# A change to a kernel

A Trainium2 kernel in raw Bass. Each change is traced through the code before it is run; then its result is given, and at the end why.

## The inputs

From the reference program:

~~~python
D_MODEL = 1024
BATCH = 1
SEQ = 256
DEPTH = 2
GRID_W = 64
CTX_LEN = 256
D_MIX = D_MODEL
HEAD_DIM = 64
CONV_CH = D_MIX // 4
CONV_K = 3
ATT_HEADS = D_MIX // 2 // HEAD_DIM
ATT_KV_HEADS = 2
ATT_GROUP = ATT_HEADS // ATT_KV_HEADS
WINDOW = 128
BLOCK = 128
GLA_HEADS = D_MIX // 4 // HEAD_DIM
GLA_DK = HEAD_DIM
GLA_DV = HEAD_DIM
GLA_RANK = 16
GLA_NORMALIZER = 16.0
GLA_CHUNK = 32
D_FF = ((8 * D_MODEL + 3 * 256 - 1) // (3 * 256)) * 256
N_MOD = 6
ROPE_BASE = 10000.0
EPS = 1e-6
COL_SIZES = (CONV_CH, CONV_CH, CONV_CH,
             ATT_HEADS * HEAD_DIM, ATT_KV_HEADS * HEAD_DIM, ATT_KV_HEADS * HEAD_DIM,
             GLA_HEADS * GLA_DK, GLA_HEADS * GLA_DK, GLA_HEADS * GLA_DV, GLA_HEADS * GLA_DV,
             2 * GLA_RANK)
N_IN = sum(COL_SIZES)
COL_SPLITS = tuple(int(v) for v in np.cumsum(COL_SIZES)[:-1])
N_MEM = 256
MLSTM_HEADS = 4
MLSTM_HEAD_DIM = D_MODEL // 16
MLSTM_WIDTH = MLSTM_HEADS * MLSTM_HEAD_DIM
MLSTM_CHUNK = 64
MLSTM_CONV = 4
def setup_inputs(seed=0):
    out = dict(first_inputs(seed))
    for name, value in second_inputs(seed + 1).items():
        if name != "x":
            out[name + "_2"] = value
    return out
def setup_inputs(seed=0):
    import zlib
    import numpy as np
    out = dict(_drawn_inputs(seed))
    spreads = {}
    factors = {'attn_sink': 3.886,
     'gla_norm_g': 3.989,
     'mlstm_b_i_2': 51.435,
     'conf_ln_b_2': 3.094,
     'norm_xattn_w_2': 3.54,
     'norm_final_w_2': 8.481,
     'mlstm_norm_w_2': 3.621}
    for name, (base, spread) in spreads.items():
        noise = np.random.default_rng([zlib.crc32(name.encode()), seed]).standard_normal(out[name].shape)
        drawn = base * np.exp(spread * noise) if base else spread * noise
        out[name] = __import__('jax').numpy.asarray(drawn.astype(out[name].dtype))
    for name, factor in factors.items():
        out[name] = (out[name] * factor).astype(out[name].dtype)
    return out
~~~

## The kernel

This version passes the check below. Parts that the changes do not touch are left out, as marked.

~~~python
from contextlib import ExitStack
import numpy as np
import concourse.bass as bass
from concourse import mybir
F32 = mybir.dt.float32
F32R = mybir.dt.float32r
U8 = mybir.dt.uint8
ALU = mybir.AluOpType
ACT = mybir.ActivationFunctionType
AX = mybir.AxisListType
P = 128
D = 1024
KT = D // P
# ... lines 14 to 16 left out
DEPTH = 2
FF = 2816
FT = FF // P
HD = 64
N_EXP = 8
PIECE = 2048
SLOTS = 6
SPLITS = 3
AHEAD = 2
FFN_PIECES = FT + 2 * FT // 4
MOD_PIECES = 6 * D // 256
EARLY = 8
NEG = -1.0e30
# ... lines 30 to 34 left out
    for layer in range(DEPTH):
# ... lines 36 to 38 left out
    for layer in range(DEPTH):
# ... lines 40 to 49 left out
for _name, _w in (("mean", P), ("pair", 2), ("ident", P), ("head_mean", P), ("tri", P), ("tri_r", P), ("ones", P),
                  ("strict", P), ("rot", P), ("iota", P), ("masks", 7 * P), ("cos", T), ("sin", T)):
    CONST[_name] = (N_CONST, N_CONST + _w)
# ... lines 53 to 62 stand in the diff
    return at[s] if s < len(at) else s - len(at) + len(kinds)
def build(nc, A, y_out):
    with ExitStack() as ctx:
# ... lines 66 to 79 left out
        Z = sb("Z", [P, FT * 2 * T])
        Zr = sb("Zr", [P, FT * 2 * T], F32R, over="Z")
# ... lines 82 to 93 left out
        rows_a = sb("rows_a", [P, 16, 256], over="a_hi")
# ... lines 95 to 97 left out
        psum = ctx.enter_context(nc.psum_tensor("psum", [P, 8, 512], F32))
        bank = [psum[:, i, :] for i in range(8)]
# ... lines 100 to 105 left out
        def v(name, layer=0, lo=0, hi=None):
# ... lines 107 to 109 left out
        def sem(name):
            if name not in sems:
                sems[name] = ctx.enter_context(nc.semaphore(name))
            return sems[name]
        def await_next(e, name, n=1):
            k = seen[e.engine, name] = seen.get((e.engine, name), 0) + n
            e.wait_ge(sem(name), k)
        def base(e, name):
            return seen.get((e.engine, name), 0)
# ... lines 119 to 131 left out
        stream = {"n": 0, "s": 0, "release": False}
        splits, wanted = {}, {}
        LOOP = 2 * FFN_PIECES
        def piece_slot(pe, it=0):
            n, s = stream["n"], stream["s"]
            stream["n"] += 1
            stream["s"] += 1
            pe.wait_ge(sem("piece_split"), s + 1 + it * LOOP)
            return ring_hi[:, s % SPLITS, :], ring_lo[:, n % SLOTS, :]
# ... lines 141 to 145 left out
        def split_ahead(e, who, more=1, it=0, upto=None):
            wanted[who] = wanted.get(who, AHEAD) + more
            end = wanted[who] if upto is None else min(wanted[who], upto)
            for s in range(splits.get(who, 0), end):
                n = split_place(s)
                raw, hi, lo = ring[:, n % SLOTS, :], ring_hi[:, s % SPLITS, :], ring_lo[:, n % SLOTS, :]
                if who == "act":
                    e.wait_ge(sem(f"piece_in_{n % SLOTS}"), 16 * (n // SLOTS + 1) + it * (16 * LOOP // SLOTS))
                    if s >= SPLITS:
                        e.wait_ge(sem("piece_used"), split_place(s - SPLITS) + 1 + it * LOOP)
                    e.activation(hi, raw, ACT.Copy).then_inc(sem("piece_rounded"), 1)
                else:
                    e.wait_ge(sem("piece_rounded"), s + 1 + it * LOOP)
                    e.tensor_tensor(lo, raw, hi.bitcast(F32), ALU.subtract).then_inc(sem("piece_split"), 1)
            splits[who] = end
        def mm(pe, *args, last_of=None, **kw):
            ins = pe.matmul(*args, **kw)
            if last_of:
                ins.then_inc(sem(last_of), 1)
            elif stream["release"]:
                ins.then_inc(sem("piece_used"), 1)
                stream["release"] = False
            return ins
# ... lines 169 to 196 left out
        def take_products(e, me, groups, who=None, between=lambda g: None, upto=None):
            for g, (_, rows_, n, evs, held) in enumerate(groups):
                if held == "new":
                    split_ahead(e, me, upto=upto)
                if whose(g, who) != me:
                    between(g)
                    continue
                await_next(e, f"product_in_{me}")
                for ev in evs:
                    if ev[0] == "copy":
                        _, out, scale, a, b = ev
                        src = bank[g % 4][0:rows_, a:b]
                        if me == "act":
                            ins = e.activation(out, src, ACT.Copy, scale=scale)
                        elif scale == 1.0:
                            ins = e.tensor_copy(out, src)
                        else:
                            ins = e.tensor_scalar(out, src, scale, None, ALU.mult)
                    elif ev[0] == "sigmoid":
                        ins = e.activation(ev[1], bank[g % 4][:, 0:n], ACT.Sigmoid)
                    elif ev[0] == "gated":
                        _, out, gate, count = ev
                        e.wait_ge(sem("product_out_act"), count)
                        ins = e.tensor_tensor(out, bank[g % 4][:, 0:n], gate, ALU.mult)
                    else:
                        _, x, gain, a, b = ev
                        ins = e.scalar_tensor_tensor(x, bank[g % 4][0:rows_, a:b], gain, x, ALU.mult, ALU.add)
                ins.then_inc(sem(f"product_out_{me}"), 1)
                between(g)
# ... lines 226 to 238 left out
        def token_major(outs, first=0, lo=0, n=256, held="new"):
# ... lines 240 to 255 left out
        def act_norm(act, n0, n1, segments, split=True, squares=True):
# ... lines 257 to 270 left out
        def dve_norm(dve, n0, n1, segments, split=True):
# ... lines 272 to 295 left out
        THREE = ((0, 0), (0, 1), (1, 0))
# ... lines 297 to 299 left out
        def pe_ffn(pe, run, off=0, first=False):
            for f in range(FT):
                w = piece_slot(pe, )
                if f >= 2:
                    pe.wait_ge(sem("hidden_full"), run * FT + f - 1)
# ... lines 305 to 315 left out
            for q in range(2 * FT):
# ... lines 317 to 319 left out
                if half == 0:
                    pe.wait_ge(sem("hidden"), run * FT + f + 1)
# ... lines 322 to 330 left out
        def act_ffn(act, run):
            for f in range(FT + 1):
                if f < FT:
                    split_ahead(act, "act")
                    act.wait_ge(sem("up"), run * FT + f + 1)
                    if f >= 2:
                        act.wait_ge(sem("hidden_full"), run * FT + f - 1)
                    act.activation(mixT[:, f % 2, 0:T], bank[2 * (f % 2)][:, 0:T], ACT.Silu)\
                       .then_inc(sem("silu"), 1)
                if f >= 1:
                    act.wait_ge(sem("hidden_full"), run * FT + f)
# ... lines 342 to 344 left out
        def dve_ffn(dve, run, off, gains):
            for f in range(FT + 1):
                if f < FT:
                    split_ahead(dve, "dve")
                    dve.wait_ge(sem("silu"), run * FT + f + 1)
                    dve.tensor_tensor(hid(f, 1, Z), mixT[:, f % 2, 0:T], bank[2 * (f % 2) + 1][:, 0:T], ALU.mult)\
                       .then_inc(sem("hidden_full"), 1)
                if f >= 1:
                    dve.wait_ge(sem("hidden_rounded"), run * FT + f)
                    dve.tensor_tensor(hid(f - 1, 1), hid(f - 1, 1, Z), hid(f - 1, 0).bitcast(F32), ALU.subtract)\
                       .then_inc(sem("hidden"), 1)
            for j in range(FT // 2):
# ... lines 357 to 360 left out
                for q in range(4 * half, 4 * half + 4):
                    dve.wait_ge(sem("down"), run * 8 + q + 1)
# ... lines 363 to 367 left out
        def pe_attention(pe, units, between=lambda i: None):
# ... lines 369 to 404 left out
        def act_attention(act, units, between=lambda i: None):
# ... lines 406 to 438 left out
        def dve_attention(dve, units, between=lambda i: None):
# ... lines 440 to 487 left out
        def b1_groups(layer):
            n = 2 * T if layer == 0 else T
            zt = lambda i, b=n: Zt[:, i, 0:b]
            g = []
            for j, tiles in enumerate(((0, 1), (2, 3), (4, 5))):
                g += feature_major([zt(i) for i in tiles], 0, n)
            for tiles in ((6, 7), (8, 9)):
                g += feature_major([zt(i) for i in tiles], 0, n, HD ** -0.5)
            g += feature_major([zt(10, 2 * T)], 0, 2 * T)
            g += token_major([tok[:, t * 384:t * 384 + P] for t in range(4)], 0, P, P, "same")
            g += feature_major([zt(11), zt(12)], 0, n, HD ** -0.5)
            g += feature_major([zt(13, 2 * T), zt(14, 2 * T)], 0, 2 * T)
            g += token_major([tok[:, t * 384 + P:(t + 1) * 384] for t in range(4)])
            g += feature_major([zt(15), zt(16)], 0, n)
            g += feature_major([lrT(0), lrT(1)], 0, 2 * T, rows_=16)
            return g
# ... lines 504 to 506 left out
        def pe_mod_piece(pe, m):
            w = whole_slot(pe)
            if m >= 2:
                pe.wait_ge(sem("mod_rows"), m - 1)
            for k in range(KT):
                q = slice(k % 4 * 32, k % 4 * 32 + 32)
                mm(pe, bank[6 + m % 2][q, 0:256], c_mat[:, k, :], w[:, k * 256:(k + 1) * 256], start=k < 4, stop=k >= 4,
                   last_of="mod_sums" if k == KT - 1 else None)
            stream["release"] = True
        def act_mod_rows(act, m, first, rows_at):
            act.wait_ge(sem("mod_sums"), m + 1)
            act.activation(rows_at[:, m - first, :], bank[6 + m % 2][:, 0:256], ACT.Copy).then_inc(sem("mod_rows"), 1)
        def pe_mod_columns(pe, first, n, rows_at):
# ... lines 520 to 533 stand in the diff
            for i, name in ((0, "norm1"), (1, "norm2")):
                lo = 8 + 24 * i
                if 2 * p <= lo < 2 * (p + n):
                    ins = dve.scalar_tensor_tensor(a1[:, layer, i, :, :], modT[:, layer, lo:lo + 8, :], 1.0,
# ... lines 538 to 545 stand in the diff
            pe.wait_ge(sem("consts_in"), 16)
            for m in range(4):
                pe_mod_piece(pe, m)
            pe_norm(pe, 0, 2 * T)
            for m in range(4, EARLY):
                pe_mod_piece(pe, m)
            pe_mod_columns(pe, 0, EARLY, rows_a)
        def act_first(act):
# ... lines 554 to 557 left out
            act_mod_rows(act, 0, 0, rows_a)
            act_mod_rows(act, 1, 0, rows_a)
            act.wait_ge(sem("x_in"), 32)
            act_squares(act, 0, 2 * T)
            for m in range(2, EARLY):
                act_mod_rows(act, m, 0, rows_a)
# ... lines 564 to 587 stand in the diff
                     (lambda k, s=s: modT[:, layer, 24 * which + k, s:s + 1])) for s in range(n // T)]
            return segs
        U = Zt[:, 19:22, :].rearrange("p a b -> p (a b)")[:, 0:2 * 2 * 258].rearrange("p (c s n) -> p c s n", c=2, s=2)
        def pe_rope(pe, layer):
            for j in range(5):
                if j >= 4:
                    await_next(pe, "rotated_read")
# ... lines 595 to 602 stand in the diff
                await_next(dve, "rotated")
                z, t = Zt[:, 6 + j, 0:T], hT[:, j, 0:T]
# ... lines 605 to 621 left out
        def b1_units(layer):
            units = []
            for s in range(2 if layer == 0 else 1):
                for h in range(8):
                    g, t = divmod(h, 4)
                    r0 = g * HD
                    for q in range(TT):
                        tq = s * T + q * P
                        keys = (0, 2 * T) if s == 0 else (T, 2 * T)
                        nk = keys[1] - keys[0]
                        if s == 0:
                            mask = const("masks", 0, 512) if q == 1 else const("masks", 384, 896)
                        else:
                            mask = const("masks", 128, 384)
                        units.append(dict(apart=None,
                            scores=[(Zt[r0:r0 + HD, 6 + t, tq:tq + P], Zt[r0:r0 + HD, 10, keys[0]:keys[1]], nk)],
                            nk=nk, mask=mask, init=v("sink", layer, h, h + 1), sink=v("sink", layer, h, h + 1),
                            v=[tok[:, b * 384 + g * HD:b * 384 + (g + 1) * HD] for b in range(keys[0] // P, keys[1] // P)],
                            rows=((h % 2) * HD, (h % 2 + 1) * HD),
                            out=mixT[(h % 2) * HD:(h % 2 + 1) * HD, 2 + h // 2, tq:tq + P]))
            return units
# ... lines 643 to 655 left out
        def pe_gla_gates(pe, layer):
            for t in range(4):
                for d in range(2):
                    ps = bank[t][:, d * 256:(d + 1) * 256]
                    mm(pe, ps, lr_ones[0:17, d, t * P:(t + 1) * P], gate_w[:, layer, d, :], start=True, stop=True,
                       last_of="gates" if d == 1 else None)
            for half in range(2):
                await_next(pe, "log_gates")
                for d in range(2):
                    for c in range(2):
                        for t in (2 * half, 2 * half + 1):
                            mm(pe, bank[4 + 2 * d + c][:, t * P:(t + 1) * P],
                               gG[:, t, d * 256 + c * P:d * 256 + (c + 1) * P],
                               const("tri" if d == 0 else "tri_r"), start=True, stop=True,
                               last_of="decays" if t == 3 else None)
            phase_end(pe)
        def act_gla_gates(act, layer):
            for half in range(2):
                act_log_sigmoid(act, Z[:, 1024 * half:1024 * (half + 1)])
            for d in range(2):
                for c in range(2):
                    await_next(act, "decays")
                    link(act, act.activation(gB[d][:, c, :], bank[4 + 2 * d + c][:, :], ACT.Copy))
                    edge = slice(P - 1, 512, P) if d == 0 else slice(0, 512, P)
                    act.activation(gD[:, d, :, c], gB[d][:, c, edge], ACT.Exp)
            phase_end(act)
        def dve_gla_gates(dve, layer):
            halves = [(gG[:, 2 * i:2 * i + 2, :].rearrange("p t c -> p (t c)"), Z[:, 1024 * i:1024 * (i + 1)])
                      for i in range(2)]
            for half, (g, t_abs) in enumerate(halves):
                for t in (2 * half, 2 * half + 1):
# ... lines 687 to 696 left out
        def gla_level(l, buf, d, n):
            h = 1 << l
# ... lines 699 to 730 stand in the diff
            n = 2 * T if layer == 0 else T
            for i, (l, d) in enumerate(gla_steps()):
# ... lines 733 to 738 stand in the diff
            nt = n // P
# ... lines 740 to 753 left out
            def scaled(i):
# ... lines 755 to 760 left out
                if i >= 2:
                    dve.wait_ge(sem("grams"), gr + nt * i)
# ... lines 763 to 766 left out
            gr = base(dve, "grams")
            own = base(dve, "gram_read")
            decay(0)
            for t in range(nt):
# ... lines 771 to 774 left out
                ins.then_inc(sem("gram_read"), 1)
            for i, (l, d) in enumerate(steps):
# ... lines 777 to 780 left out
                for t in range(nt):
                    dve.wait_ge(sem("grams"), gr + nt * (i + 1) + t + 1)
                    dve.wait_ge(sem("gram_read"), own + nt * i + t + 1)
                    dve.copy_predicated(by_bank(t), mask, grams(t))\
# ... lines 785 to 790 stand in the diff
            await_next(pe, "queries_decayed")
            first = {t: True for t in outs}
            for d in range(2):
                for i, t in enumerate(ORDER[d]):
                    if i > 0 and t in outs:
                        await_next(pe, "state")
                        for c in range(2):
                            mm(pe, bank[t][:, c * P:(c + 1) * P], gS[:, d, c, :], gQ[:, d, t, c, :],
                               start=first[t] and c == 0, stop=False, skip_group_check=True,
                               last_of="state_used" if c == 1 else None)
                        first[t] = False
# ... lines 802 to 804 left out
                    if i < 3:
# ... lines 806 to 810 left out
                        for c in range(2):
# ... lines 812 to 821 stand in the diff
                       tok[:, t * 384 + P + h * HD:t * 384 + P + (h + 1) * HD], gA[:, t, h, :],
                       start=False, stop=True, skip_group_check=True, last_of="gla_sum" if h == 3 else None)
            phase_end(pe)
        def act_gla_out(act, layer):
# ... lines 826 to 831 left out
            for d in range(2):
                for i, t in enumerate(ORDER[d][:3]):
# ... lines 834 to 838 left out
                                             bias=gB[d][:, c, edge:edge + 1])
# ... lines 840 to 850 stand in the diff
            outs = (0, 1, 2, 3) if layer == 0 else (0, 1)
# ... lines 852 to 857 left out
            for d in range(2):
                for i, t in enumerate(ORDER[d][:3]):
# ... lines 860 to 865 left out
                    for c in range(2):
                        for r in range(2):
                            rr = slice(r * HD, (r + 1) * HD)
# ... lines 869 to 871 left out
                                                           ALU.mult, ALU.add)
# ... lines 873 to 880 stand in the diff
            return n, Z[:, 0:2 * n].rearrange("p (c n) -> p c n", c=2)
        def pe_gla_norm(pe, layer):
            for c in range(2):
                await_next(pe, "gla_squared")
                n = 2 * T if layer == 0 else T
                mm(pe, bank[4 + c][:, 0:n], const("head_mean"), gSq[:, c, 0:n], start=True, stop=True,
                   last_of="gla_mean_square")
# ... lines 888 to 959 left out
        def dve_convs(dve, layer):
            spread = len(B2_WHO) - 4
            def step(g):
# ... lines 963 to 968 left out
                if g == 3:
                    dve.wait_ge(sem("product_out_dve"), base(dve, "product_in_dve"))
# ... lines 971 to 1146 left out
        g_part = [a_hi[:, 4 * i:4 * i + 2, :].rearrange("p a b -> p (a b)") for i in range(2)]
# ... lines 1148 to 1193 left out
        def pe_router(pe):
# ... lines 1195 to 1202 left out
            for b, last in ((1, "tri"), (2, "ones")):
                mm(pe, bank[b][:, 0:N_EXP], const("ones"), RK[:, 0, :], start=True, stop=False)
                mm(pe, bank[b][:, 0:N_EXP], const(last), RK[:, 1, :], start=False, stop=True,
                   last_of="choice_counts" if b == 2 else None)
# ... lines 1207 to 1223 left out
        def pe_gather(pe, pre, r):
            pe.wait_ge(sem(pre + "_selected"), r + 1)
            for k in range(KT):
                for t in range(2):
                    mm(pe, bank[6 + k // 4][:, (k % 4) * P:(k % 4 + 1) * P], h_tok[:, t, k * P:(k + 1) * P],
                       select[:, t, :], start=t == 0, stop=t == 1,
                       last_of=pre + "_gathered" if k == KT - 1 and t == 1 else None)
# ... lines 1231 to 1246 left out
        def dve_gather(dve, pre, r):
            dve.wait_ge(sem(pre + "_slots_rounded"), r + 1)
            dve.tensor_tensor(g_part[1], psum[:, 6:8, :].rearrange("p a b -> p (a b)"), g_part[0].bitcast(F32),
                              ALU.subtract).then_inc(sem(pre + "_slots_split"), 1)
        def pe_expert(pe, pre, r, i, it):
# ... lines 1252 to 1261 left out
            pe.wait_ge(sem(pre + "_slots_split"), r + 1)
# ... lines 1263 to 1277 stand in the diff
                    pe_scatter(pe, pre, r, i)
            turn(PAIRS - 1)
            for q in range(2 * FT):
                half, f = divmod(q, FT)
                if q % 4 == 0:
                    w = piece_slot(pe, it=it)
                if half == 0 and f % 2 == 0:
                    pe.wait_ge(sem(pre + "_hidden"), r * PAIRS + f // 2 + 1)
                if f == 0:
                    pe.wait_ge(sem(pre + "_y_copied"), r * 2 + half + 1)
                for m, (wp, ap) in enumerate(THREE):
                    last = f == FT - 1 and m == 2
                    mm(pe, bank[4 + half], hid_e(f, ap), w[wp][:, (q % 4) * 512:(q % 4 + 1) * 512],
                       start=f == 0 and m == 0, stop=last, last_of=pre + "_down" if last else None)
                if q % 4 == 3:
                    stream["release"] = True
                if q == FT + 1:
                    pe.wait_ge(sem(pre + "_x_added"), r * 4 + 4)
                    pe_gather(pe, pre, r + 1)
        def act_expert(act, pre, r, i, it):
            for j in range(PAIRS + 1):
                if j < PAIRS:
                    split_ahead(act, "act", 2, it=it)
                    act.wait_ge(sem(pre + "_up"), r * PAIRS + j + 1)
                    if j >= 2:
                        act.wait_ge(sem(pre + "_full"), r * PAIRS + j - 1)
                    act.activation(silu_b[j % 2].rearrange("p (c n) -> p c n", c=2),
                                   bank[j % 2].rearrange("p (c n) -> p c n", c=2)[:, :, 0:P], ACT.Silu)\
                       .then_inc(sem(pre + "_silu"), 1)
                if j >= 1:
                    act.wait_ge(sem(pre + "_turned"), r * PAIRS + j)
                    out = Zr[:, (j - 1) * 4 * P:j * 4 * P].rearrange("p (c u n) -> p c u n", c=2, u=2)[:, :, 0, :]
                    act.activation(out, bank[2 + (j - 1) % 2][:, 0:T].rearrange("p (c n) -> p c n", c=2), ACT.Copy)\
                       .then_inc(sem(pre + "_rounded"), 1)
            for j in range(PAIRS):
                split_ahead(act, "act", it=it)
                if j == PAIRS // 2 + 1:
                    act.wait_ge(sem(pre + "_down"), r * 2 + 1)
                    act.activation(y_e[:, 0:512], bank[4], ACT.Copy).then_inc(sem(pre + "_y_copied"), 1)
                    act_gather(act, pre, r + 1, 1 - i)
            act.wait_ge(sem(pre + "_down"), r * 2 + 2)
            act.activation(y_e[:, 512:1024], bank[5], ACT.Copy).then_inc(sem(pre + "_y_copied"), 1)
        def dve_expert(dve, pre, r, i, it, following):
            for j in range(PAIRS + 1):
                if j < PAIRS:
                    split_ahead(dve, "dve", 2, it=it)
                    dve.wait_ge(sem(pre + "_silu"), r * PAIRS + j + 1)
                    if j >= 2:
                        dve.wait_ge(sem(pre + "_turned"), r * PAIRS + j - 1)
                    dve.tensor_tensor(hid_tok[j % 2].rearrange("p (c n) -> p c n", c=2),
                                      silu_b[j % 2].rearrange("p (c n) -> p c n", c=2),
                                      bank[j % 2].rearrange("p (c n) -> p c n", c=2)[:, :, P:2 * P], ALU.mult)\
                       .then_inc(sem(pre + "_full"), 1)
                if j >= 1:
                    dve.wait_ge(sem(pre + "_rounded"), r * PAIRS + j)
                    parts = Zr[:, (j - 1) * 4 * P:j * 4 * P].rearrange("p (c u n) -> p c u n", c=2, u=2)
                    dve.tensor_tensor(parts[:, :, 1, :], bank[2 + (j - 1) % 2][:, 0:T].rearrange("p (c n) -> p c n", c=2),
                                      parts[:, :, 0, :].bitcast(F32), ALU.subtract).then_inc(sem(pre + "_hidden"), 1)
                if j == 2:
                    dve_add_scattered(dve, pre, r)
            for j in range(PAIRS):
                split_ahead(dve, "dve", it=it)
                if j == 0:
                    dve_select(dve, pre, r + 1, following)
                if j == PAIRS // 2 + 1:
                    dve_gather(dve, pre, r + 1)
        def pe_experts(pe, pre, first):
# ... lines 1345 to 1353 stand in the diff
        def act_experts(act, pre, first):
            n0, w0 = splits["act"], wanted["act"]
# ... lines 1356 to 1372 stand in the diff
            if stream["release"]:
                pe.drain().then_inc(sem("piece_used"), 1)
                stream["release"] = False
# ... lines 1376 to 1382 left out
        def _(sp):
            sp.dma_start(c_in[:, :], A["c"]).then_inc(sem("c_in"), 16)
            sp.dma_start(cst[:, 0:N_FIRST], A["constants"][:, 0:N_FIRST]).then_inc(sem("consts_in"), 16)
            def load(n, s):
                src = A["stream"][n] if isinstance(n, int) else A["stream"][bass.ds(n, 1)].rearrange("o p c -> (o p) c")
                sp.dma_start(ring[:, s, :], src).then_inc(sem(f"piece_in_{s}"), 16)
            for n in range(2 * SLOTS):
# ... lines 1390 to 1397 left out
                if n == EARLY:
                    sp.dma_start(cst[:, N_FIRST:N_CONST], A["constants"][:, N_FIRST:N_CONST]).then_inc(sem("rest_in"), 16)
                    sp.dma_start(Z[:, 0:2 * LEVELS * P], A["level_masks"]).then_inc(sem("rest_in"), 16)
# ... lines 1401 to 1410 left out
            with sp.If(sp.value_load(overflow[0:1, 0:1], min_val=0, max_val=1) > 0):
                again = N_EXP * FFN_PIECES
                with sp.Fori(0, again // SLOTS, 1) as r:
# ... lines 1414 to 1421 left out
        def _(pe):
            for layer in range(DEPTH):
# ... lines 1424 to 1427 left out
                    pe_norm(pe, 0, 2 * T)
# ... lines 1429 to 1435 stand in the diff
                pe_gla_out(pe, layer)
# ... lines 1437 to 1440 left out
                pe_ffn(pe, 2 * layer, first=True)
# ... lines 1442 to 1447 left out
            for layer in range(DEPTH):
# ... lines 1449 to 1452 left out
                pe_attention(pe, mlstm_units())
# ... lines 1454 to 1467 left out
                if layer == 0:
                    pe_ffn(pe, 3, first=True)
                    phase_end(pe)
                else:
# ... lines 1472 to 1476 left out
                    with pe.If(pe.value_load(overflow[0:1, 0:1], min_val=0, max_val=1) > 0):
                        pe_experts(pe, "o", N_EXP // 2)
# ... lines 1479 to 1482 left out
        def _(act):
            for layer in range(DEPTH):
                n = 2 * T if layer == 0 else T
# ... lines 1486 to 1495 stand in the diff
                act_gla_out(act, layer)
                act_gla_norm(act, layer)
                act_split_mix(act, KT, n)
                take_products(act, "act", out_groups(KT, n, gate_gain(layer, 0), 2), "dve")
# ... lines 1500 to 1505 left out
            act_norm(act, 0, T, [(0, T, None, None)], split=False)
            phase_end(act)
            phase_end(act)
            for layer in range(DEPTH):
                act_norm(act, 0, T, b2_seg("norm_mix", layer))
                act_outs[layer] = base(act, "product_in_act")
                take_products(act, "act", b2_groups(layer), B2_WHO)
# ... lines 1513 to 1534 left out
                else:
                    take_products(act, "act", router_groups())
# ... lines 1537 to 1540 left out
                    with act.If(act.value_load(overflow[0:1, 0:1], min_val=0, max_val=1) > 0):
                        act_experts(act, "o", N_EXP // 2)
                    act.nop()
                    phase_end(act)
            act_norm(act, 0, T, [(0, T, None, None)], split=False)
        @block.vector
        def _(dve):
            for layer in range(DEPTH):
# ... lines 1549 to 1551 left out
                dve_norm(dve, 0, 2 * T, b1_segments(layer, 0, 2 * T))
                if layer == 0:
# ... lines 1554 to 1563 stand in the diff
                dve_gla_out(dve, layer)
                dve_gla_norm(dve, layer)
                dve_split_mix(dve, KT, n)
                take_products(dve, "dve", out_groups(KT, n, gate_gain(layer, 0), 2), "dve")
# ... lines 1568 to 1573 left out
            dve_norm(dve, 0, T, [(0, T, (lambda k: v("final1", 0, k, k + 1)), None)], split=False)
# ... lines 1575 to 1579 left out
            for layer in range(DEPTH):
                dve_norm(dve, 0, T, b2_seg("norm_mix", layer))
                take_products(dve, "dve", b2_groups(layer), B2_WHO, dve_convs(dve, layer))
# ... lines 1583 to 1625 left out
def constants():
# ... lines 1627 to 1645 left out
    after = np.where(r[None, :] >= r[:, None], 0.0, NEG)
    upto = np.where(r[None, :] <= r[:, None], 0.0, NEG)
# ... lines 1648 to 1657 left out
    lv = np.zeros((P, 2 * LEVELS, P), np.float32)
    s, q = r[:, None], r[None, :]
    for l in range(LEVELS):
# ... lines 1661 to 1664 left out
    return out, lv.reshape(P, -1)
def by_columns(w, width=256):
    k, n = w.shape
    return w.reshape(k // P, P, n // width, width).transpose(2, 1, 0, 3).reshape(-1, P, PIECE)
def ffn_pieces(gate, up, down):
    g = gate.reshape(KT, P, FT, P).transpose(2, 1, 0, 3)
# ... lines 1671 to 1676 stand in the diff
def rows(x):
    x = np.asarray(x).reshape(1, -1)
    return np.broadcast_to(x, (P, x.shape[1]))
def kernel(**inputs):
# ... lines 1681 to 1683 left out
    pieces = []
    mods = np.concatenate([by_columns(i["w_mod"][l]) for l in range(DEPTH)], 0)
    heads = np.array([64 * h + k for t in range(4) for h in (t, t + 4) for k in range(64)])
    for l in range(DEPTH):
        w = i["w_in"][l]
# ... lines 1689 to 1697 stand in the diff
        w = i["w_in_2"][l]
        w = np.concatenate([w[:, 1288:1544], w[:, 1032:1288], w[:, 0:512], w[:, 1024:1032], w[:, 3080:3088],
                            np.zeros((D, 240), np.float32), w[:, 512:1024], w[:, 1544:3080]], 1)
        pieces += [by_columns(w), by_columns(i["w_out_2"][l]), by_columns(i["xattn_w_q_2"][l]),
                   by_columns(i["xattn_w_kv_2"][l]), by_columns(i["xattn_w_o_2"][l], 512)]
        if l == 0:
            pieces += ffn_pieces(i["ffn_w_gate_2"][0], i["ffn_w_up_2"][0], i["ffn_w_down_2"][0])
# ... lines 1705 to 1712 stand in the diff
        vec[:, a:b] = cols
# ... lines 1714 to 1741 left out
    arrays = dict(
        stream=np.concatenate(pieces, 0), xT=turned(i["x"][0]), ctxT=turned(i["ctx"][0]), memT=turned(i["mem_2"][0]),
# ... lines 1744 to 1753 left out
~~~

## The check

Each version is built for the chip and then run in the instruction-level simulator with its race detector on. The run must end, and the outputs must be finite and agree with the reference within bounds. A version can fail by a data race, a semaphore race, a deadlock, NaN or inf, wrong values, a read of memory that it has not written, or a refusal by the build. The simulator fills memory that was never written with NaN and refuses most reads of bytes that still belong to an earlier tile. The race detector takes semaphore waits and drains, with what follows from them, as order. Queue order serves between TensorE's matmuls and transposes, except in the row-tile case below; on another engine it does not order a compute instruction's write after an earlier compute instruction's read, whatever the distance. It also counts as data races, when nothing orders them, two engines on one PSUM bank and 32-partition quadrant, reads included; two matmuls from different row tiles of one tiling mode into one bank and quadrant; and two Pool instructions in which different Q7 cores both read or both write the same 16 partitions, the cores being counted from each operand's start partition. A wait on an engine's compute instruction covers its earlier compute instructions. Most reads of SBUF or PSUM bytes last written under another tensor's name are refused, padding included.

## Change 1, to the kernel above

~~~diff
--- before.py
+++ after.py
@@ -53,10 +53,12 @@
     N_CONST += _w
 LEVELS = 7
 N_FIRST = CONST["pair"][1]
-MID = 2 * MOD_PIECES - 2 * EARLY
-FIRST_SPLITS = 11
+WINDOWS = (MOD_PIECES, 2 * MOD_PIECES - EARLY - MOD_PIECES)
+IN_SPLITS = 11
+FIRST_SPLITS = (IN_SPLITS, 2 * IN_SPLITS + 4 + 2 * FFN_PIECES)
 def stream_kinds():
-    return ["mod"] * EARLY + ["split"] * FIRST_SPLITS + ["mod"] * (MID + EARLY)
+    return (["mod"] * EARLY + ["split"] * FIRST_SPLITS[0] + ["mod"] * WINDOWS[0]
+            + ["split"] * (FIRST_SPLITS[1] - FIRST_SPLITS[0]) + ["mod"] * WINDOWS[1])
 def split_place(s):
     kinds = stream_kinds()
     at = [n for n, kind in enumerate(kinds) if kind == "split"]
@@ -520,14 +522,13 @@
             pe.wait_ge(sem("mod_rows"), first + n)
             for m in range(first, first + n):
                 for j in range(2):
-                    mm(pe, bank[7][:, 4 * m + 2 * j:4 * m + 2 * j + 2], rows_at[:, m - first, j * P:(j + 1) * P],
+                    mm(pe, bank[7][:, 256 + 4 * m + 2 * j:258 + 4 * m + 2 * j], rows_at[:, m - first, j * P:(j + 1) * P],
                        const("pair"), start=True, stop=True,
                        last_of="mod_columns" if m == first + n - 1 and j == 1 else None)
         def dve_mod_take(dve, first, n):
-            await_next(dve, "mod_columns")
             layer, p = divmod(first, MOD_PIECES)
             link(dve, dve.tensor_tensor(modT[:, layer, 2 * p:2 * (p + n), :],
-                                        bank[7][:, 4 * first:4 * (first + n)].rearrange("p (j s) -> p j s", s=2),
+                                        bank[7][:, 256 + 4 * first:256 + 4 * (first + n)].rearrange("p (j s) -> p j s", s=2),
                                         v("b_mod", layer, 2 * p, 2 * (p + n)).unsqueeze(2).to_broadcast([P, 2 * n, 2]),
                                         ALU.add))
             dve.nop().then_inc(sem("mod_taken"), 1)
@@ -538,8 +539,9 @@
                                                    v(name, layer).unsqueeze(2).to_broadcast([P, KT, 2]),
                                                    ALU.add, ALU.mult)
                     link(dve, ins)
-        MID_BATCHES = ((EARLY, MOD_PIECES - EARLY), (MOD_PIECES, MID - (MOD_PIECES - EARLY)))
-        LAST_MOD = 2 * MOD_PIECES - EARLY
+        IN_ROPE = (range(EARLY, EARLY + 6), range(MOD_PIECES + EARLY, MOD_PIECES + EARLY + 4))
+        IN_HEADS = (range(IN_ROPE[0].stop, IN_ROPE[0].stop + 4), range(0))
+        IN_LEVELS = (range(IN_HEADS[0].stop, MOD_PIECES + EARLY), range(IN_ROPE[1].stop, 2 * MOD_PIECES))
         def pe_first(pe):
             pe.wait_ge(sem("c_cleared"), 1)
             await_next(pe, "c_ready")
@@ -564,24 +566,23 @@
         def dve_first(dve):
             dve.memset(c_mat[:, :, :], 0.0).then_inc(sem("c_cleared"), 1)
             dve.wait_ge(sem("vectors_in"), 16)
+            await_next(dve, "mod_columns")
             dve_mod_take(dve, 0, EARLY)
             dve.wait_ge(sem("x_in"), 32)
-        def pe_mod_mid(pe, i):
-            if i < MID:
-                if i == MOD_PIECES - EARLY + 1:
-                    pe.wait_ge(sem("mod_taken"), 2)
-                pe_mod_piece(pe, EARLY + i)
-            for first, n in MID_BATCHES:
-                if i + EARLY == first + n:
-                    pe_mod_columns(pe, first, n, rows_a)
-        def act_mod_mid(act, i):
-            for first, n in MID_BATCHES:
-                if first <= i - 1 + EARLY < first + n:
-                    act_mod_rows(act, i - 1 + EARLY, first, rows_a)
-        def dve_mod_mid(dve, i):
-            for first, n in MID_BATCHES:
-                if i + EARLY == first + n + 1:
-                    dve_mod_take(dve, first, n)
+        def pe_mod_heads(pe, i):
+            if i < len(IN_HEADS[0]):
+                pe_mod_piece(pe, IN_HEADS[0][i])
+            if i == len(IN_HEADS[0]) + 1:
+                pe_mod_columns(pe, EARLY, IN_HEADS[0].stop - EARLY, rows_a)
+        def act_mod_heads(act, i):
+            if 0 < i <= len(IN_HEADS[0]):
+                act_mod_rows(act, IN_HEADS[0][i - 1], EARLY, rows_a)
+        def dve_mod_heads(dve, i):
+            if i == len(IN_HEADS[0]) + 2:
+                await_next(dve, "mod_columns")
+                dve_mod_take(dve, EARLY, IN_HEADS[0].stop - EARLY)
+        def batch(layer):
+            return (IN_LEVELS[0].start if layer == 0 else IN_ROPE[1].start), IN_LEVELS[layer].stop
         def b1_segments(layer, which, n):
             segs = [(s * T, (s + 1) * T,
                      (lambda k, s=s: a1[:, layer, which, k, s:s + 1]),
@@ -595,8 +596,12 @@
                 mm(pe, bank[j % 4][:, 0:T], const("rot"), Zt[:, 6 + j, 0:T], start=True, stop=True,
                    last_of="rotated")
             advance(pe, "rotated_read", 4)
+            for m in IN_ROPE[layer]:
+                pe_mod_piece(pe, m)
             phase_end(pe)
         def act_rope(act, layer):
+            for m in IN_ROPE[layer]:
+                act_mod_rows(act, m, IN_ROPE[layer].start, rows_a)
             phase_end(act)
         def dve_rope_conv(dve, layer):
             for j in range(5):
@@ -699,32 +704,42 @@
             x = buf[:, :, 0:n].rearrange("p c (b u h) -> p c b u h", u=2, h=h)
             return x[:, :, :, 0, :], x[:, :, :, 1, :]
         def gram(t, h):
-            return bank[2 * t + h % 2][:, (h // 2) * P:(h // 2 + 1) * P]
+            return bank[2 * (t % 3) + h % 2][:, (2 * (t // 3) + h // 2) * P:(2 * (t // 3) + h // 2 + 1) * P]
         def grams(t):
-            return psum[:, 2 * t:2 * t + 2, 0:2 * P].rearrange("p u (v n) -> p u v n", v=2)
+            half = t // 3 * 2 * P
+            return psum[:, 2 * (t % 3):2 * (t % 3) + 2, half:half + 2 * P].rearrange("p u (v n) -> p u v n", v=2)
         def by_bank(t):
             return gA[:, t].rearrange("p (v u) n -> p u v n", v=2)
         def gla_steps():
             return [(l, d) for l in range(LEVELS) for d in range(2)]
         def pe_gla_levels(pe, layer):
             tiles = range(4 if layer == 0 else 2)
+            rd = base(pe, "gram_read")
             for t in tiles:
+                if t == 3:
+                    pe.wait_ge(sem("gram_read"), rd + 1)
                 for h in range(4):
                     r = slice((h % 2) * HD, (h % 2 + 1) * HD)
                     mm(pe, gram(t, h), GK[r, h // 2, t * P:(t + 1) * P],
                        GQ[r, h // 2, t * P:(t + 1) * P], start=True, stop=True,
                        last_of="grams" if h == 3 else None)
-            rd = base(pe, "gram_read")
             nt = len(tiles)
             for i, (l, d) in enumerate(gla_steps()):
                 await_next(pe, "level")
                 for t in tiles:
-                    pe.wait_ge(sem("gram_read"), rd + i * nt + t + 1)
+                    if t == 3:
+                        pe.wait_ge(sem("gram_read"), rd + (i + 1) * nt + 1)
+                    else:
+                        pe.wait_ge(sem("gram_read"), rd + i * nt + (nt if t == 0 else t + 1))
                     for h in range(4):
                         r = slice((h % 2) * HD, (h % 2 + 1) * HD)
                         m = gM[i % 2][r, h // 2, t * P:(t + 1) * P]
                         mm(pe, gram(t, h), m, m, start=True, stop=True,
                            last_of="grams" if h == 3 else None)
+                if i < len(IN_LEVELS[layer]):
+                    pe_mod_piece(pe, IN_LEVELS[layer][i])
+            first, end = batch(layer)
+            pe_mod_columns(pe, first, end - first, rows_a)
             advance(pe, "gram_read", nt * (1 + 2 * LEVELS))
             phase_end(pe)
         def act_gla_levels(act, layer):
@@ -733,6 +748,10 @@
                 await_next(act, "level_decay")
                 e = gE[i % 2][:, :, 0:n]
                 act.activation(e, e, ACT.Exp).then_inc(sem("level_exp"), 1)
+                if 1 <= i <= len(IN_LEVELS[layer]):
+                    act_mod_rows(act, IN_LEVELS[layer][i - 1], batch(layer)[0], rows_a)
+            if len(IN_LEVELS[layer]) == 2 * LEVELS:
+                act_mod_rows(act, IN_LEVELS[layer][-1], batch(layer)[0], rows_a)
             phase_end(act)
         def dve_gla_levels(dve, layer):
             n = 2 * T if layer == 0 else T
@@ -785,6 +804,12 @@
                        .then_inc(sem("gram_read"), 1)
             advance(dve, "grams", nt * (1 + 2 * LEVELS))
             advance(dve, "gram_read", nt * (1 + 2 * LEVELS))
+            first, end = batch(layer)
+            await_next(dve, "mod_columns")
+            if layer == 0:
+                dve_mod_take(dve, first, MOD_PIECES - first)
+                first = MOD_PIECES
+            dve_mod_take(dve, first, end - first)
             phase_end(dve)
         def pe_gla_out(pe, layer):
             outs = (0, 1, 2, 3) if layer == 0 else (0, 1)
@@ -812,10 +837,6 @@
                             mm(pe, bank[5][:, c * P:(c + 1) * P], gKt[:, c * P:(c + 1) * P],
                                tok[:, t * 384 + P + c * P:t * 384 + P + (c + 1) * P], start=True, stop=True,
                                last_of="state_step" if c == 1 else None)
-                    if layer == 0:
-                        pe_mod_piece(pe, LAST_MOD + 4 * d + i)
-            if layer == 0:
-                pe_mod_columns(pe, LAST_MOD, EARLY, rows_a)
             for t in outs:
                 for h in range(4):
                     mm(pe, bank[t][(h % 2) * HD:(h % 2 + 1) * HD, (h // 2) * P:(h // 2 + 1) * P],
@@ -840,11 +861,6 @@
                     ins.then_inc(sem("key_exp"), 1)
                     await_next(act, "keys_turned")
                     act.activation(gKt, bank[4][:, 0:256], ACT.Copy).then_inc(sem("keys_copied"), 1)
-                    if layer == 0:
-                        act_mod_rows(act, LAST_MOD + 3 * d + i, LAST_MOD, rows_a)
-            if layer == 0:
-                for m in (6, 7):
-                    act_mod_rows(act, LAST_MOD + m, LAST_MOD, rows_a)
             advance(act, "keys_decayed", 1)
             phase_end(act)
         def dve_gla_out(dve, layer):
@@ -873,8 +889,6 @@
                     link(dve, ins)
                     dve.nop().then_inc(sem("state"), 1)
                 await_next(dve, "state_used")
-            if layer == 0:
-                dve_mod_take(dve, LAST_MOD, EARLY)
             phase_end(dve)
         def gla_o(layer):
             n = 2 * T if layer == 0 else T
@@ -1263,15 +1277,16 @@
             for j in range(PAIRS):
                 if j >= 2:
                     pe.wait_ge(sem(pre + "_full"), r * PAIRS + j - 1)
-                for c in range(2):
-                    w = piece_slot(pe, it=it)
-                    for k in range(KT):
-                        for m, (wp, ap) in enumerate(THREE):
-                            last = k == KT - 1 and m == 2
-                            mm(pe, bank[j % 2][:, c * 256:(c + 1) * 256], g_part[ap][:, k * P:(k + 1) * P],
-                               w[wp][:, k * 256:(k + 1) * 256], start=k == 0 and m == 0, stop=last,
-                               last_of=pre + "_up" if last and c else None)
-                    stream["release"] = True
+                for k in range(KT):
+                    if k % 4 == 0:
+                        w = piece_slot(pe, it=it)
+                    for m, (wp, ap) in enumerate(THREE):
+                        last = k == KT - 1 and m == 2
+                        mm(pe, bank[j % 2], g_part[ap][:, k * P:(k + 1) * P],
+                           w[wp][:, k % 4 * 512:(k % 4 + 1) * 512], start=k == 0 and m == 0, stop=last,
+                           last_of=pre + "_up" if last else None)
+                    if k % 4 == 3:
+                        stream["release"] = True
                 if j >= 1:
                     turn(j - 1)
                 if j == 2:
@@ -1345,9 +1360,14 @@
             n0, s0 = stream["n"], stream["s"]
             pe_gather(pe, pre, 0)
             release_now(pe)
-            with pe.Fori(0, N_EXP // 2, 1) as e:
-                for i in range(2):
-                    pe_expert(pe, pre, e * 2 + i, i, e + first)
+            if first:
+                with pe.Fori(0, N_EXP // 2, 1) as e:
+                    for i in range(2):
+                        pe_expert(pe, pre, e * 2 + i, i, e + first)
+                    release_now(pe)
+            else:
+                for r in range(N_EXP):
+                    pe_expert(pe, pre, r, r % 2, 0)
                 release_now(pe)
             pe_scatter(pe, pre, N_EXP, 0)
             stream["n"], stream["s"] = n0, s0
@@ -1356,17 +1376,25 @@
             for _ in range(2):
                 act.nop().then_inc(sem(pre + "_y_copied"), 1)
             act_gather(act, pre, 0, 0)
-            with act.Fori(0, N_EXP // 2, 1) as e:
-                for i in range(2):
-                    act_expert(act, pre, e * 2 + i, i, e + first)
+            if first:
+                with act.Fori(0, N_EXP // 2, 1) as e:
+                    for i in range(2):
+                        act_expert(act, pre, e * 2 + i, i, e + first)
+            else:
+                for r in range(N_EXP):
+                    act_expert(act, pre, r, r % 2, 0)
             splits["act"], wanted["act"] = n0, w0
         def dve_experts(dve, pre, first):
             n0, w0 = splits["dve"], wanted["dve"]
             dve_select(dve, pre, 0, slice(0, 1))
             dve_gather(dve, pre, 0)
-            with dve.Fori(0, N_EXP // 2, 1) as e:
-                for i in range(2):
-                    dve_expert(dve, pre, e * 2 + i, i, e + first, bass.ds(e * 2 + i + 1, 1))
+            if first:
+                with dve.Fori(0, N_EXP // 2, 1) as e:
+                    for i in range(2):
+                        dve_expert(dve, pre, e * 2 + i, i, e + first, bass.ds(e * 2 + i + 1, 1))
+            else:
+                for r in range(N_EXP):
+                    dve_expert(dve, pre, r, r % 2, 0, slice(r + 1, r + 2))
             dve_add_scattered(dve, pre, N_EXP)
             splits["dve"], wanted["dve"] = n0, w0
         def release_now(pe):
@@ -1429,7 +1457,7 @@
                 pe_products(pe, b1_groups(layer), "h_split")
                 phase_end(pe)
                 pe_rope(pe, layer)
-                pe_attention(pe, b1_units(layer), (lambda i: pe_mod_mid(pe, i)) if layer == 0 else lambda i: None)
+                pe_attention(pe, b1_units(layer), (lambda i: pe_mod_heads(pe, i)) if layer == 0 else lambda i: None)
                 phase_end(pe)
                 pe_gla_gates(pe, layer)
                 pe_gla_levels(pe, layer)
@@ -1486,10 +1514,10 @@
                 if layer == 0:
                     act_first(act)
                 act_norm(act, 0, 2 * T, b1_segments(layer, 0, 2 * T), squares=layer > 0)
-                take_products(act, "act", b1_groups(layer), upto=FIRST_SPLITS if layer == 0 else None)
+                take_products(act, "act", b1_groups(layer), upto=FIRST_SPLITS[layer])
                 phase_end(act)
                 act_rope(act, layer)
-                act_attention(act, b1_units(layer), (lambda i: act_mod_mid(act, i)) if layer == 0 else lambda i: None)
+                act_attention(act, b1_units(layer), (lambda i: act_mod_heads(act, i)) if layer == 0 else lambda i: None)
                 phase_end(act)
                 act_gla_gates(act, layer)
                 act_gla_levels(act, layer)
@@ -1554,10 +1582,10 @@
                     dve.wait_ge(sem("rest_in"), 48)
                     link(dve, dve.tensor_copy(lvl_mask[:, :, :].rearrange("p l n -> p (l n)"), Z[:, 0:2 * LEVELS * P]))
                 dve.memset(lr_ones, 1.0).then_inc(sem("masks_taken"), 1)
-                take_products(dve, "dve", b1_groups(layer), upto=FIRST_SPLITS if layer == 0 else None)
+                take_products(dve, "dve", b1_groups(layer), upto=FIRST_SPLITS[layer])
                 phase_end(dve)
                 dve_rope_conv(dve, layer)
-                dve_attention(dve, b1_units(layer), (lambda i: dve_mod_mid(dve, i)) if layer == 0 else lambda i: None)
+                dve_attention(dve, b1_units(layer), (lambda i: dve_mod_heads(dve, i)) if layer == 0 else lambda i: None)
                 phase_end(dve)
                 dve_gla_gates(dve, layer)
                 dve_gla_levels(dve, layer)
@@ -1671,6 +1699,10 @@
     u = up.reshape(KT, P, FT, P).transpose(2, 1, 0, 3)
     d = down.reshape(FT, P, 2, 512).transpose(2, 0, 1, 3).reshape(2 * FT // 4, 4, P, 512).transpose(0, 2, 1, 3)
     return [np.concatenate([g, u], 3).reshape(FT, P, PIECE), d.reshape(-1, P, PIECE)]
+def expert_pieces(gate, up, down):
+    g, d = ffn_pieces(gate, up, down)
+    g = g.reshape(FT // 2, 2, P, 2, KT // 2, 2 * P).transpose(0, 3, 2, 4, 1, 5)
+    return [g.reshape(FT, P, PIECE), d]
 def columns(x, tile=P):
     x = np.asarray(x)
     return x.reshape(-1, P).T
@@ -1689,9 +1721,9 @@
         none = np.zeros((D, 112), np.float32)
         w = np.concatenate([w[:, 0:768], w[:, 768:1280][:, heads], w[:, 1280:2576], none, w[:, 2576:2592], none], 1)
         if l == 0:
-            pieces += [mods[0:EARLY], by_columns(w), mods[EARLY:], by_columns(i["w_out"][l])]
+            pieces += [mods[0:EARLY], by_columns(w), mods[EARLY:EARLY + MOD_PIECES], by_columns(i["w_out"][l])]
         else:
-            pieces += [by_columns(w), by_columns(i["w_out"][l])]
+            pieces += [by_columns(w), mods[EARLY + MOD_PIECES:], by_columns(i["w_out"][l])]
         for _ in range(2 if l == 0 else 1):
             pieces += ffn_pieces(i["w_up"][l][:, 0:FF], i["w_up"][l][:, FF:2 * FF], i["w_down"][l])
     for l in range(DEPTH):
@@ -1705,8 +1737,8 @@
         else:
             pieces.append(by_columns(np.concatenate([i["router_w_2"][0], np.zeros((D, 248), np.float32)], 1)))
             for e in range(N_EXP):
-                pieces += ffn_pieces(i["moe_w_gate_2"][0, e], i["moe_w_up_2"][0, e], i["moe_w_down_2"][0, e])
-    pieces.append(ffn_pieces(i["moe_w_gate_2"][0, 0], i["moe_w_up_2"][0, 0], i["moe_w_down_2"][0, 0])[0][0:AHEAD])
+                pieces += expert_pieces(i["moe_w_gate_2"][0, e], i["moe_w_up_2"][0, e], i["moe_w_down_2"][0, e])
+    pieces.append(pieces[-2 * N_EXP][0:AHEAD])
     vec = np.zeros((P, N_VEC), np.float32)
     def put(name, layer, cols):
         a, b = VEC[name, layer]
~~~

### Trace

1. The diff, in order.
   - `WINDOWS`, `FIRST_SPLITS`, `stream_kinds`: order of "mod" and "split" pieces in the ring.
   - `pe_mod_columns`, `dve_mod_take`: bank 7 columns move from `4*m` to `256 + 4*m`; the `mod_columns` wait moves to the callers.
   - `IN_ROPE`, `IN_HEADS`, `IN_LEVELS` replace `MID_BATCHES` and `LAST_MOD`; new `pe/act/dve_mod_heads` and `batch`.
   - `pe_rope`, `act_rope`: mod pieces on banks 6 and 7, rows into `rows_a`.
   - `gram`, `grams`, `pe_gla_levels`: four token tiles packed in banks 0-5; mod pieces between levels.
   - `act_gla_levels`, `dve_gla_levels`: rows and takes. The `gla_out` functions lose theirs.
   - `pe_expert`: one 512-wide product; `expert_pieces` repacks the weights; first expert pass unrolled in Python.
   - `kernel`: the stream is reordered to match.

2. Stream order. `MOD_PIECES` = 6*1024/256 = 24 and `EARLY` = 8. `WINDOWS` = (24, 16). `FFN_PIECES` = 22 + 11 = 33, so `FIRST_SPLITS` = (11, 22+4+66 = 92). The kinds are 8 mod, 11 split, 24 mod, 81 split, 16 mod. The host writes `mods[0:8]`, 11 input pieces, `mods[8:32]`, 4 + 66 pieces, 11 pieces, `mods[32:]`. Layer 1's input ends at split 11+4+66+11 = 92. The two sides agree.

3. Piece ranges. `IN_ROPE` = (8..13, 32..35), `IN_HEADS` = (14..17, none), `IN_LEVELS` = (18..31, 36..47). All of 8..47 is covered once, in stream order. `rows_a` has 16 rows: layer 0 uses 8..17 as rows 0..9, then `batch(0)` = (18, 32) as rows 0..13; layer 1 uses `batch(1)` = (32, 48) as rows 0..15. All fit.

4. Bank 7 columns. For m = 47 the last column is 256 + 188 + 3 = 447, inside 512, and mod sums keep to 0:256. A `start=True` there clears bits over the bank, not data, as the Trainium skill's PSUM page states. `pe_mod_columns` waits `mod_rows >= first + n`, so every open sum in bank 7 has been read by then. Closed.

5. Ring release and deadlock in the levels. The PE issues piece i after the grams of step i; piece m waits `mod_rows >= m - 1`, the rows of m-2. ACT writes the rows of piece i-1 in iteration i, after the exp that step i needs. For i = 13 the last piece's rows come after the loop, under `len(...) == 2 * LEVELS`; layer 1's twelve are taken by iteration 12. Each wait is met by earlier work. In the levels the first matmul after a mod piece carries no `last_of`, so it posts that piece's release. No cycle is visible.

6. Gram packing: can the PE write bank 0 or 1 while DVE reads it? Tile 3 shares banks 0 and 1 with tile 0, columns 256:512. Initially tile 3 waits `rd + 1`, the read of tile 0. In step i tile 0 waits `rd + i*nt + nt`, which with nt = 4 is the read of tile 3 from the previous round; tile 3 then waits `rd + (i+1)*4 + 1`, the read of tile 0 in this round. Tiles 1 and 2 wait for their own reads. With nt = 2 tile 0 waits `i*2 + 2` and tile 1 the same. DVE reads tile t after `grams` counts t+1. Both directions are closed by counts.

7. Experts. The new piece holds four k-tiles by 512 columns: `reshape(FT//2, 2, P, 2, KT//2, 2*P)` splits f, p, gate/up, k and columns. Assuming the ffn layout k-major with 256 columns [gate, up] per f, axis 3 would be a k half, axis 4 the k within it, and axis 5 the 256 columns. Transpose (0,3,2,4,1,5) gives pair, k half, p, k, f of the pair, columns, so one k gives 512 columns as read by `k % 4 * 512`. The accumulation group spans the bank with one start at k = 0. The slice `pieces[-2 * N_EXP]` is the first expert's up array, as each expert adds two arrays. Consistent.

8. Takes: does each `dve_mod_take` find what it reads? First call: `(0, 8)`, layer 0, p = 0, writing `modT[:, 0, 0:16]`. The norm1 test has lo = 8: 0 <= 8 < 16, and it reads 8:16. Good. Norm2 has lo = 32, which is not below 16.

9. Heads call: `dve_mod_take(dve, EARLY, IN_HEADS[0].stop - EARLY)` is (8, 10). `divmod(8, 24)` = (0, 8), so `modT[:, 0, 16:36]` is written. The unchanged lines follow: `lo = 8 + 24 * i` gives 32 for "norm2", and `if 2 * p <= lo < 2 * (p + n)` is 16 <= 32 < 36, true. The instruction then reads `modT[:, layer, lo:lo + 8, :]`, columns 32:40 of layer 0. Columns 36:40 come from pieces 18 and 19.

10. Are pieces 18 and 19 taken earlier by any path? They are `IN_LEVELS[0]`'s first two, taken by `dve_mod_take(dve, 18, 6)` in `dve_gla_levels`, after the attention phase. The previous version's batch was (8, 16), columns 16:48, so the same test held with all eight columns present. In the new version columns 36:40 of layer 0 are unwritten on every schedule.

11. Is `a1[:, 0, 1]` formed again later? The levels call has p = 18: 36 <= 32 is false. The layer 1 calls are (24, 8), with 0 <= 32 < 16 false, and (32, 16), with 16 <= 32 < 48 true for layer 1 only. So nothing repairs `a1[:, 0, 1, 4:8]`, which `b1_segments(layer, which, n)` takes as gain for the second norm. The condition and its operand are printed; no hidden line stands between the write and the read inside the branch.

12. Weighing. Ring order, gram packing, expert layout and bank 7 columns close. The heads take reads eight `modT` columns when four have never been written; it is certain, and lies early, at the end of layer 0's attention. The race detector has nothing earlier in the printed lines. The forecast is a read of unwritten bytes. The simulator's NaN fill makes a NaN report of the same fault the nearest alternative.

Verdict before the run: it reads memory that it has not written, or goes out of bounds (chance of passing: 4 in 100).

### Result

The version read memory that it had not written, or went out of bounds.

~~~text
RuntimeError: Attempt to read data for sbuf tensor modT_65 (id: 22) accessed memory that's partially uninitialized
~~~

## Trying a fix

Step 9 found this: `modT` in the message is the operand of the "norm2" branch in the heads take (8, 10), written only to column 36 of the needed 32:40. The branch must run in the take that writes its last column, `lo + 7`.

~~~diff
--- before.py
+++ after.py
@@ -535,5 +535,5 @@
             for i, name in ((0, "norm1"), (1, "norm2")):
                 lo = 8 + 24 * i
-                if 2 * p <= lo < 2 * (p + n):
+                if 2 * p < lo + 8 <= 2 * (p + n):
                     ins = dve.scalar_tensor_tensor(a1[:, layer, i, :, :], modT[:, layer, lo:lo + 8, :], 1.0,
                                                    v(name, layer).unsqueeze(2).to_broadcast([P, KT, 2]),
~~~

The new test holds for (0, 8) and (24, 8) on "norm1", and for (18, 6) and (32, 16) on "norm2"; each gain is formed once, with its eight columns written. The layer 0 "norm2" gain now comes in `dve_gla_levels`, before its use. No count moves. What remains is what the first stop hid: the level banks, `rows_a` over `a_hi` beside left-out buffers, and the expert layout. Chance of passing: 70 in 100.

The patched version passed the check.

The run confirms the cause and the whole one-line patch in the simulator; the patched version was not run on a chip. It cures the fault: the fold waits for the take that completes its block. It gives up folding layer 0's "norm2" gain during attention. "The branch must run in the take that writes its last column" is too strong: any later point before the gain's use would do. With the old guard, a heads batch of pieces 8 to 19 would also complete the block. The second norm that uses the gain, and `link`, stand on left-out lines, so that the gain comes before its use rests on the passing run.

## Why change 1 failed

The deciding rule, that unwritten bytes may as a rule not be read, is the check's; that the block must be complete comes from the code. The old guard tested only that the block's first column lies in the batch. The original kernel had the same guard and was protected by its batch (8, 16), columns 16 to 47.

A chip would be harmed too (not run): with the old guard nothing forms the gain again, so `a1[:, 0, 1, 4:8]` would keep values built from stale bytes.

The trace in hindsight. Step 9 decided it, with steps 10 and 11 showing that nothing writes columns 36:40 first or recomputes the gain. The counts there stand: 14 + 4 = 18, 18 - 8 = 10, 2 * 18 = 36.

Step 12 is false in "at the end of layer 0's attention": `dve_mod_heads` takes the batch at `i == len(IN_HEADS[0]) + 2`, which is i = 6, while layer 0 has two sequences of eight heads, so at least 16 units. The place where `between` is called is left out.

Step 7 said "Assuming the ffn layout", though `ffn_pieces` prints it and it agrees. Its list "f, p, gate/up, k and columns" is wrong: no axis of that reshape splits gate from up, which are the two halves of the 256 columns, and axis 3 is the k half, as its next sentence says. The patched version keeps the ring order, gram packing and expert layout, which settles those doubts for the simulator.

To carry over. When a change cuts a batch boundary, check every consumer guarded only by its block's first index: every index up to the block's last, here columns 32 to 39 and not just 32, must be written before the consumer runs.
